# A change to a kernel

A Trainium2 kernel in raw Bass. Each change is traced through the code before it is run; then its result is given, and at the end why.

## The inputs

From the reference program:

~~~python
D_MODEL = 1024
BATCH = 1
SEQ = 256
DEPTH = 2
CHUNK = 64
Q_BLOCK = 128
N_A_LAYERS = (DEPTH + 1) // 2
N_B_LAYERS = DEPTH - N_A_LAYERS
A_HEADS = 16
A_HEAD_DIM = D_MODEL // A_HEADS
B_HEADS = 16
NOPE_DIM = 64
ROPE_DIM = 32
V_DIM = 64
Q_RANK = 768
KV_RANK = 256
ROPE_THETA = 10000.0
N_EXPERTS = 16
N_GROUPS = 4
EXPERTS_PER_GROUP = N_EXPERTS // N_GROUPS
GROUP_SCORE_TOP = 2
TOP_K = 2
D_EXPERT = 512
EPS = 1e-6
DEPTH_2 = 4
N_MIXERS = 3
N_RET = (DEPTH_2 + 2) // 3
N_MOBA = (DEPTH_2 + 1) // 3
N_DIFF = DEPTH_2 // 3
RET_HEADS = 4
RET_DK = D_MODEL // RET_HEADS
RET_DV = 2 * RET_DK
RET_CHUNK = 128
ROPE_BASE = 10000.0
ATTN_HEADS = 16
HEAD_DIM = D_MODEL // ATTN_HEADS
MOBA_BLOCK = 256
MOBA_TOPK = 3
MOBA_Q_CHUNK = 16
DIFF_HEADS = ATTN_HEADS // 2
DIFF_V_DIM = 2 * HEAD_DIM
ATTN_Q_BLOCK = 128
REL_BUCKETS = 32
REL_MAX_EXACT = REL_BUCKETS // 2
REL_MAX_DISTANCE = 1024
D_FF = 4 * D_MODEL
NEG = -1e30
_drawn_inputs = setup_inputs
def setup_inputs(seed=0):
    out = dict(first_inputs(seed))
    for name, value in second_inputs(seed + 1).items():
        if name != "x":
            out[name + "_2"] = value
    return out
def setup_inputs(seed=0):
    import zlib
    import numpy as np
    out = dict(_drawn_inputs(seed))
    spreads = {}
    factors = {'b_norm_g': 8.0,
     'b_q_norm_g': 8.0,
     'moba_q_norm_2': 8.0,
     'moba_k_norm_2': 8.0,
     'diff_q_norm_2': 8.0,
     'diff_k_norm_2': 8.0,
     'diff_subln_2': 22.395}
    for name, (base, spread) in spreads.items():
        noise = np.random.default_rng([zlib.crc32(name.encode()), seed]).standard_normal(out[name].shape)
        drawn = base * np.exp(spread * noise) if base else spread * noise
        out[name] = __import__('jax').numpy.asarray(drawn.astype(out[name].dtype))
    for name, factor in factors.items():
        out[name] = (out[name] * factor).astype(out[name].dtype)
    return out
~~~

## The kernel

This version passes the check below. Parts that the changes do not touch are left out, as marked.

~~~python
from contextlib import ExitStack
import numpy as np
import concourse.bass as bass
from concourse import mybir
F32 = mybir.dt.float32
F32R = mybir.dt.float32r
I32 = mybir.dt.int32
ALU = mybir.AluOpType
ACT = mybir.ActivationFunctionType
X = mybir.AxisListType.X
P = 128
S = 256
TB = S // P
D = 1024
KD = D // P
HEADS = 16
HD = D // HEADS
NOPE, ROPE = 64, 32
QK_B = NOPE + ROPE
Q_RANK, KV_RANK = 768, 256
CHUNK_B = 64
EXPERTS, GROUPS = 16, 4
PER_GROUP = EXPERTS // GROUPS
# ... lines 24 to 29 left out
NEG = -1e30
RAW = 6
HIGH = 3
WIN = 128
LIGHT = 3
# ... lines 35 to 57 left out
    chunked = np.where((q + P) // CHUNK_B >= c // CHUNK_B, f(0), f(NEG)).astype(f)
    ident = np.eye(P, dtype=f)
# ... lines 60 to 75 left out
    slot_of = (q + WIN * np.arange(LIGHT + 2)[None, :]).astype(f)
# ... lines 77 to 97 left out
        at = self.n.get(what, 0)
# ... lines 99 to 117 left out
def norm_plan(p, after, late=False):
    n = Phase()
    n.after, n.late = after, late
# ... lines 121 to 126 left out
    n.by_block = late
# ... lines 128 to 151 left out
    m.nth, m.order = nth, order
    m.norm = Phase()
    m.norm.after = m.norm.turned_after = p.n["update"]
    m.norm.stat, m.norm.scaled, m.norm.turn = p.stat(TB, D), p.take("scaled"), p.take("turn", 4)
    m.router, router.fill = router, p.take("fill")
    m.ranks = p.fills(1)[0]
    m.gather = p.fills(KD // 2)
    m.places = p.fills(1)[0]
    m.unit_use = [Use(p.take("use")) for _ in range(UNITS)]
    m.first = p.take("gated", UNITS)
# ... lines 162 to 170 left out
    for at, e in enumerate(order):
# ... lines 172 to 183 left out
        for _, w in m.units[at]:
            in_half[w % 2].append((at, w))
    for half in in_half:
        for i, (at, w) in enumerate(half):
# ... lines 188 to 191 left out
    for at in range(EXPERTS):
        for _, w in m.units[at]:
            if (at, w) in m.starts:
                m.needs[at, w] = filled[w % 2]
        for _, w in m.units[at]:
# ... lines 197 to 212 left out
    m.norm = norm_plan(p, p.n["update"], late=True)
    m.first, m.ready = p.take("gated", FF_PARTS), p.take("ready", FF_PARTS)
# ... lines 215 to 232 left out
    r.norm = norm_plan(p, p.n["update"], late=True)
    if j == 0:
        r.norm.turned_after = r.turned_after
# ... lines 236 to 246 left out
    a.norm = norm_plan(p, p.n["update"], late=True)
# ... lines 248 to 250 left out
    a.diff = diff
    att = attention_plan(p, (name + "_w_out_2", 0))
    if diff:
        a.o_stat = [p.stat(TB * HEADS // 4, 2 * HD) for _ in range(2)]
    a.att = att
    return a
def make_plan():
# ... lines 258 to 263 left out
    p.a_proj, p.cum = [], []
    for j in range(6):
        p.a_proj.append(p.proj("tok", "a_w_in", 0, j))
        p.cum.append(p.fills(1)[0] if j < 5 else None)
    p.take("mod", 4)
# ... lines 269 to 275 stand in the diff
    for at, k in zip((13, 14, 15), (3, 2, 2)):
        n = p.take("mod", k)
        p.moe0.evals[at] = range(n, n + k)
    p.kv_mods = p.mods(3)
    lt = p.latents = Phase()
    lt.after = p.n["update"]
# ... lines 282 to 289 left out
    p.kv_up = p.fills(3) + [Use(p.take("use"), chunk=p.kv_piece)]
# ... lines 291 to 296 left out
    p.take("mod", 4)
# ... lines 298 to 304 stand in the diff
    p.ret0 = retention_plan(p, 0)
# ... lines 306 to 308 left out
    p.diff = softmax_layer_plan(p, "diff", True)
# ... lines 310 to 313 left out
def spread(ap, axis, n):
    shape = list(ap.shape)
    return ap.unsqueeze(axis).to_broadcast(shape[:axis] + [n] + shape[axis:])
def build(nc, w, table, out, rel_scratch):
    plan = make_plan()
    ctx = ExitStack()
    with ctx:
        def sb(name, shape, dt=F32):
            return ctx.enter_context(nc.sbuf_tensor(name, shape, dt))
        def sem(name):
            return ctx.enter_context(nc.semaphore(name))
# ... lines 325 to 336 left out
        router_w = sb("router_w", [P, KD, EXPERTS])
        router_g = sb("router_g", [P, KD, EXPERTS])
        shift_row = sb("shift_row", [P, EXPERTS])
# ... lines 340 to 345 left out
        mod = sb("mod", [P, 112])
# ... lines 347 to 367 left out
        route = sb("route", [P, 10, TB * EXPERTS])
        group_order = sb("group_order", [P, GROUPS], I32)
        heavy_order = sb("heavy_order", [P, PER_GROUP], I32)
        with nc.sbuf_tensor("rounded", [P, 19 * 1024], F32R) as rounded:
# ... lines 372 to 375 left out
        ranks, place = logs[:, 0:3 * GROUPS], logs[:, 12:52]
        heavy_one, least_one, least, least_count = place[:, 32:36], logs[:, 80:84], logs[:, 84:85], logs[:, 85:86]
        in_heavy, least_marks, move, other = logs[:, 86:88], logs[:, 88:92], logs[:, 92:94], logs[:, 94:96]
        share = logs[:, 52:60].rearrange("p (b e) -> p b e", b=TB)
        slot_share = logs[:, 60:80]
        ident, upto_m = squares[:, 0:P], squares[:, P:2 * P]
        ones_col = squares[:, 2 * P - 1:2 * P]
        causal, chunked = masks[:, 0:S], masks[:, S:2 * S]
        inv_rope = small[:, 0:ROPE // 2]
        descending, ascending, after_it = (small[:, ROPE // 2 + GROUPS * i:ROPE // 2 + GROUPS * (i + 1)] for i in range(3))
        slot_of = small[:, ROPE // 2 + 3 * GROUPS:]
# ... lines 387 to 392 left out
        bias0 = work[:, 13312:15360].rearrange("p (h t) -> p h t", h=HEADS)
        bias1 = work[:, 15360:19456].rearrange("p (h t) -> p h t", h=HEADS)
# ... lines 395 to 426 left out
        for name, at, k in (("moe0", 16896, 4), ("moe1", 12288, 2)):
# ... lines 428 to 436 left out
        sel_T = rounded[:, 13568:14848].rearrange("p (w t) -> p w t", w=LIGHT + 2)
# ... lines 438 to 461 left out
        thin_high, thin_low = thin_parts[:, :, 0, :], thin_parts[:, :, 1, :]
# ... lines 463 to 468 stand in the diff
        SH1, SC1, G1, SH2, SC2, G2 = (k * KD for k in range(6))
        pairs = [ctx.enter_context(nc.psum_tensor(f"pair{i}", [P, 1024], F32)) for i in range(2)]
        Y = ctx.enter_context(nc.psum_tensor("Y", [P, 2048], F32))
        first_mods = [Y[:, 512 * i:512 * i + 4] for i in range(FIRST_MODS)]
        y_sum = Y[:, :].rearrange("p (b n) -> p b n", b=TB)
        norm_at = [512 * (k % 4) + S * (k // 4) for k in range(KD)]
        norm_ps = [Y[:, 512 * (k % 4) + S * (k // 4):512 * (k % 4) + S * (k // 4 + 1)] for k in range(KD)]
# ... lines 476 to 481 stand in the diff
        later_loaded = sem("later_loaded")
        x_loaded = sem("x_loaded")
        raw_loaded = [[sem(f"raw_loaded{i}_{q}") for q in range(2)] for i in range(RAW)]
# ... lines 485 to 488 left out
        fill_done = sem("fill_done")
# ... lines 490 to 500 left out
        first_gain = sem("first_gain")
# ... lines 502 to 513 stand in the diff
        emptied = [sem(f"emptied{i}") for i in range(2)]
# ... lines 515 to 533 left out
        users_ready = sem("users_ready")
# ... lines 535 to 540 stand in the diff
        tmp_made = sem("tmp_made")
# ... lines 542 to 555 left out
        o_taken = sem("o_taken")
# ... lines 557 to 578 left out
        def pair(use):
            return pairs[use.u % 2]
# ... lines 581 to 596 left out
        def wait_free(eng, use):
            if use.u >= 2:
                eng.wait_ge(emptied[use.u % 2], use.u // 2)
        def heads_of(area, dh=HD):
# ... lines 601 to 643 left out
        def row_blocks(name, r0, c0, at=None):
# ... lines 645 to 824 left out
        def _(pe):
# ... lines 826 to 889 left out
            def token_product(use, k_blocks=KD, n=512, other_half=None, inputs=(hT_high, hT_low), k0=0, block_ready=None):
# ... lines 891 to 894 left out
                for j in range(2):
# ... lines 896 to 899 left out
                    first = (half + 1) // 2 if half > 1 else half
# ... lines 901 to 919 left out
            def thin_product(use, other_half):
# ... lines 921 to 930 left out
                for b in range(TB):
                    ps, tokens = pair(use)[:, 512 + b * 16:512 + (b + 1) * 16], thin_sums[:, b * P:(b + 1) * P]
                    nc.tensor.matmul(ps, tokens, ident[0:32, 0:16], start=True, stop=False)
# ... lines 934 to 957 stand in the diff
                    last = nc.tensor.matmul(out[:, f:f + 1], mod_total(m)[:, f * P:(f + 1) * P], ones_col,
                                            start=True, stop=True)
                return last
            def modulation(mod_use):
                m, use = mod_use
                wait_free(pe, use)
                mod_product(m, pair(use)[:, 0:4]).then_inc(fill_done, 1)
            def modulations(ms, use):
                wait_free(pe, use)
                for i, m in enumerate(ms):
                    last = mod_product(m, pair(use)[:, 4 * i:4 * i + 4])
                last.then_inc(fill_done, 1)
            def first_modulation(m):
                mod_product(m, first_mods[m]).then_inc(modulated, 1)
# ... lines 972 to 1033 left out
            def transposes(use, src, k0, n=4, waits=None):
# ... lines 1035 to 1042 left out
                last.then_inc(fill_done, 1)
            def keep_busy(n):
                for _ in range(n):
                    nc.tensor.matmul(Y[:, 0:P], ident, upto_m, start=True, stop=True)
            def norm(n, between=None):
# ... lines 1048 to 1054 left out
                if between is not None:
# ... lines 1056 to 1068 stand in the diff
                        if b or bank >= 2:
                            turn(b, bank)
                            last = turn(b, bank + 4)
                    last.then_inc(norm_turned, 1)
# ... lines 1073 to 1084 left out
            def turn_heads(use, src, g, dh):
                wait_free(pe, use)
                ps = quads(pair(use)[:, :])
                for b in range(TB):
                    for i in range(4):
# ... lines 1090 to 1096 stand in the diff
                    if a.packed:
# ... lines 1098 to 1110 left out
                def scores(n):
                    g, qb = n // 2, n % 2
# ... lines 1113 to 1119 left out
                    last.then_inc(fill_done, 1)
                def turn_round(n):
                    qb, at = n % 2, a.unit + n
# ... lines 1123 to 1125 left out
                    for i in range(4):
                        for kb in range(qb + 1):
                            last = nc.tensor.transpose(pT_ps[:, i, kb * P:(kb + 1) * P],
                                                       probs_of(a, n)[:, i, kb * P:(kb + 1) * P], ident)
# ... lines 1130 to 1135 stand in the diff
                    for i in range(4):
                        h, at_o = 4 * g + head_at(i), head_at(i) * dv
                        v0 = (h * HD) if dv == HD else (h // 2) * dv
# ... lines 1139 to 1174 left out
            def attention_done(a):
                def wait(j):
                    pe.wait_ge(o_taken, a.unit + 4 + 4 * j)
                return wait
            def values_kept(use):
                def wait():
                    wait_emptied(pe, use)
                return wait
            def place_tokens(m):
                use = m.ranks
                ones_m = ones_col.to_broadcast([P, P])
                here = [route[:, 4, 24 + GROUPS * b:24 + GROUPS * (b + 1)] for b in range(TB)]
                wait_free(pe, use)
                pe.wait_ge(here_ready, m.nth + 1)
                counts, first, second = (pair(use)[:, GROUPS * i:GROUPS * (i + 1)] for i in range(3))
# ... lines 1190 to 1194 left out
            def gather_tokens(m):
# ... lines 1196 to 1208 left out
                for j in range(2):
                    light(j, xn_low, False).then_inc(fill_done, 1)
                for j in range(2, KD // 2):
                    wait_free(pe, m.gather[j])
                    light(j, xn_high, True)
                    light(j, xn_low, False).then_inc(fill_done, 1)
            def count_users(m):
# ... lines 1216 to 1218 left out
                counts, first, second = (Y[:, EXPERTS * i:EXPERTS * (i + 1)] for i in range(3))
# ... lines 1220 to 1223 left out
                nc.tensor.matmul(second, upto_m, users[1], start=False, stop=True).then_inc(users_counted, 1)
            def gather_heavy(m):
                pe.wait_ge(heavy_sel_ready, m.nth + 1)
                for k in range(KD):
                    ps, ks = Y[:, k * S:(k + 1) * S], slice(k * P, (k + 1) * P)
                    for b in range(TB):
                        nc.tensor.matmul(ps, xn_high[:, b, ks], sel[:, b, SLOTS:], start=(b == 0), stop=False)
# ... lines 1231 to 1256 stand in the diff
                    for q in range(2):
# ... lines 1258 to 1270 left out
                def gate_free(units):
                    for v, _ in units:
                        if v < 2:
                            wait_free(pe, m.unit_use[v])
# ... lines 1275 to 1328 left out
                for at in range(EXPERTS):
# ... lines 1330 to 1344 left out
                    if heavy:
                        down(at - 1)
                        if at in m.evals:
                            modulate(at)
# ... lines 1349 to 1356 stand in the diff
                    if at and not heavy:
                        if at == 1:
                            pe.wait_ge(tmp_made, 2 * m.nth + 2)
                        down(at - 1)
                pe.wait_ge(act_ready, m.acts + UNITS)
                pe.wait_ge(mods_taken, eval_base(m) + evals)
                last_units = m.units[EXPERTS - 1]
                turn(last_units)
                gate_rows([unit_gate(m, v) for v in (UNITS - 2, UNITS - 1)], MOD[m.nth] + G2).then_inc(gate_filled, 1)
                down(EXPERTS - 1)
                pe.wait_ge(gate_taken, m.nth + 1)
                wait_taken(pe, m, LIGHT - 1)
# ... lines 1369 to 1371 left out
                wait_taken(pe, m, LIGHT + 1)
                wait_taken(pe, m, LIGHT)
                for b in range(TB):
                    return_tokens(b, 0, range(LIGHT, LIGHT + 2))
                    return_tokens(b, 1, range(LIGHT, LIGHT + 2)).then_inc(fill_done, 1)
            def mlp(m):
                ready = norm_by_block(m.norm)
                for j in range(FF_PARTS + 1):
                    if j == 2 and m.rel is not None:
                        pe.wait_ge(rel_in_loaded, 16 * N_REL)
                        wait_free(pe, m.rel)
                        nc.tensor.matmul(pair(m.rel)[0:16, 0:S], rel_in, onehot, start=True, stop=True).then_inc(fill_done, 1)
# ... lines 1384 to 1450 left out
            for j in range(6):
                token_product(plan.a_proj[j])
                use, ones_m = plan.cum[j], ones_col.to_broadcast([P, P])
                if j == 0:
# ... lines 1455 to 1458 left out
                    nc.tensor.matmul(pair(use)[:, HEADS:2 * HEADS], upto_m, logf[:, 1, :],
                                     start=False, stop=True).then_inc(fill_done, 1)
                elif j < 5:
                    wait_free(pe, use)
                    ps = quads(pair(use)[:, :])
                    for i in range(4):
# ... lines 1465 to 1469 left out
                        last = nc.tensor.matmul(ps[:, i, P:S], f1, upto_m, start=False, stop=True)
                    last.then_inc(fill_done, 1)
# ... lines 1472 to 1481 stand in the diff
            def turn_latent(b, k):
                return nc.tensor.transpose(norm_ps[k][:, b * P:(b + 1) * P], xn[:, b, k * P:(k + 1) * P], ident)
# ... lines 1484 to 1544 left out
            def turn_keys(g):
                if g == 0:
                    pe.wait_ge(rope_keys_ready, 1)
                wait_emptied(pe, plan.kv_up[g])
                turn_heads(plan.att_b.k[g], b_k, g, QK_B)
            def b_modulation(i):
                mod_product(STAGES["b"][i], first_mods[i]).then_inc(b_modulated, 1)
# ... lines 1552 to 1561 left out
            b_modulation(3)
# ... lines 1563 to 1572 stand in the diff
                ready = norm_by_block(a.norm)
# ... lines 1574 to 1576 left out
                if a.diff:
                    def o_wait(j):
                        pe.wait_ge(o_ready, j + 1)
                    dv = 2 * HD
                else:
                    o_wait, dv = attention_done(a.att), HD
                attention(a.att, HD, q_area, k_area, v_area, qT_area, kT_area, o_area, dv, o_wait,
# ... lines 1584 to 1590 left out
        def _(se):
            links, fed = [0], [0]
            def link(ins):
                links[0] += 1
                ins.then_inc(achain, 1)
                se.wait_ge(achain, links[0])
# ... lines 1597 to 1608 left out
            def squares_of(src, dst, stat, waits=None, scales=None):
                for b in range(TB):
                    if waits is not None:
                        waits(b)
                    scale = {} if scales is None else {"scale": scales[:, b:b + 1]}
# ... lines 1614 to 1622 left out
            def norm_high(n, g, shift=None, tmp=None):
                for j, use in enumerate(n.uses):
                    wait_full(se, use)
                    ps = quads(pair(use)[:, :])
                    for i in range(4):
# ... lines 1628 to 1630 left out
                        else:
                            last = nc.scalar.activation(quads_of(tmp, j)[:, i, :], ps[:, i, :], ACT.Identity,
                                                        bias=mod[:, shift + k:shift + k + 1], scale=g[:, k:k + 1])
# ... lines 1634 to 1661 left out
            def attention(a, dh, qT, q_scale=None, o_scale=None, o=None, o_stat=None):
# ... lines 1663 to 1677 left out
                def o_squares(n):
                    g, qb = n // 2, n % 2
# ... lines 1680 to 1717 left out
            def experts(m, layer):
# ... lines 1719 to 1741 left out
                def heavy_copies():
                    se.wait_ge(heavy_gathered, m.nth + 1)
                    for j in range(2):
                        for i in range(4):
                            k = 4 * j + i
                            last = modulated_copy(heavy_tmp[:, j, i, :], Y[:, k * S:(k + 1) * S], k)
                        last.then_inc(tmp_made, 1)
# ... lines 1749 to 1768 left out
                for at in range(EXPERTS):
                    units, earlier = m.units[at], m.units[at - 1] if at else []
# ... lines 1771 to 1784 stand in the diff
                    feed(u + 5)
# ... lines 1786 to 1795 left out
                if layer:
                    wait_mod(se, STAGES["moe1"][-1], 8)
                    se.dma_start(final_gain, w["final_norm_g"].unsqueeze(0).to_broadcast([P, D])).then_inc(gain_loaded, 16)
                wait_piece(se, 2 * m.up[EXPERTS - 1] + 1)
# ... lines 1800 to 1991 left out
        def _(ve):
            links, fed, sums = [0], [0], [0]
            V = nc.vector
            def link(ins):
                links[0] += 1
                ins.then_inc(vchain, 1)
                ve.wait_ge(vchain, links[0])
            def empties(use, ins):
                ins.then_inc(emptied[use.u % 2], 1)
# ... lines 2001 to 2087 left out
            def update(last_chunk, gate=None, kept=None, ahead=4):
# ... lines 2089 to 2093 left out
                for b in range(TB):
# ... lines 2095 to 2099 left out
                    elif gate is None:
                        V.tensor_tensor(x[:, b, :], x[:, b, :], y_sum[:, b, :], ALU.add).then_inc(updated, 1)
# ... lines 2102 to 2108 stand in the diff
                    if k_scale is None:
                        empties(use, V.tensor_copy(dst, src))
# ... lines 2111 to 2115 left out
                def o_scaled(j):
                    ve.wait_ge(rs_ready, o_stat[j] + 1)
                    heads = tokpair(o)[:, :, 512 * j:512 * (j + 1)].rearrange("p b (h d) -> p b h d", d=2 * HD)
                    r = rs[:, o_stat[j] % 2, 0:8].rearrange("p (b h) -> p b h", b=TB)
                    V.tensor_tensor(heads, heads, spread(r, 3, 2 * HD), ALU.mult).then_inc(o_ready, 1)
# ... lines 2121 to 2127 left out
                    V.tensor_reduce(negmax[:, n % 3, :], s, X, ALU.max, negate=True).then_inc(max_ready, 1)
# ... lines 2129 to 2134 stand in the diff
                    heads = o_ps[n % 2][:, 0:4 * dv].rearrange("p (h d) -> p h d", h=4)
                    r = spread(recip[:, n % 2, :], 2, dv)
                    o_g = tokpair(o)[:, qb, g * 256:(g + 1) * 256]
                    if not diff:
                        V.tensor_tensor(o_g.rearrange("p (h d) -> p h d", h=4), heads, r, ALU.mult).then_inc(o_taken, 1)
                        return
                    V.tensor_tensor(diff_tmp.rearrange("p j i d -> p (j i) d"), heads, r, ALU.mult).then_inc(o_taken, 1)
                    ve.wait_ge(o_taken, a.unit + n + 1)
# ... lines 2143 to 2166 left out
            def routing(m):
                R = [route[:, k, :] for k in range(10)]
# ... lines 2169 to 2185 left out
                first, here = R[4][:, 10:12], R[4][:, 24:32]
                def by_block(ap):
                    return ap.rearrange("p (b g) -> p b g", b=TB)
# ... lines 2189 to 2193 left out
                V.tensor_tensor(by_block(here), by_block(mark), spread(first, 2, GROUPS), ALU.is_equal).then_inc(here_ready, 1)
# ... lines 2195 to 2197 left out
                link(V.tensor_tensor(fours(R[6]), fours(R[6]), spread(descending, 1, G8), ALU.mult))
                link(V.tensor_reduce(m1, fours(R[6]), X, ALU.max))
# ... lines 2200 to 2206 stand in the diff
                empties(m.ranks, V.tensor_copy(ranks[:], pair(m.ranks)[:, 0:3 * GROUPS]))
# ... lines 2208 to 2227 left out
                V.tensor_tensor(xn_low, xn, xn_high.bitcast(F32), ALU.subtract).then_inc(xn_low_made, 1)
# ... lines 2229 to 2233 left out
                V.tensor_tensor(fours(R[6]), fours(R[6]), spread(here, 2, 4), ALU.mult).then_inc(users_ready, 1)
# ... lines 2235 to 2238 left out
                link(V.tensor_tensor(R[9].rearrange("p (b e) -> p b e", b=TB), R[1].rearrange("p (b e) -> p b e", b=TB),
                                     spread(R[5][:, 18:20], 2, EXPERTS), ALU.mult))
# ... lines 2241 to 2253 stand in the diff
                                     Y[:, 0:3 * EXPERTS].rearrange("p (i g j) -> p i g j", i=3, g=GROUPS),
                                     spread(spread(heavy_one, 1, 3), 3, PER_GROUP), ALU.mult))
                link(V.tensor_reduce(chosen.rearrange("p (i j) -> p i j", i=3),
                                     counted.rearrange("p (i g j) -> p i j g", i=3, g=GROUPS), X, ALU.add))
                link(V.tensor_reduce(least_count, chosen[:, 0:4], X, ALU.min))
                link(V.scalar_tensor_tensor(least_marks, chosen[:, 0:4], least_count, descending, ALU.is_le, ALU.mult))
                link(V.tensor_reduce(least, least_marks, X, ALU.max))
                link(V.tensor_scalar(least_one, descending, least, None, ALU.is_equal))
                users4, users, is_user = R[2][:, 12:20], R[2][:, 20:22], R[2][:, 22:24]
                both, marked = R[3][:, 0:16], R[7]
                link(V.tensor_tensor(users4.rearrange("p (b j) -> p b j", b=TB), chosen[:, 4:12].rearrange("p (b j) -> p b j", b=TB),
                                     spread(least_one, 1, TB), ALU.mult))
                link(V.tensor_reduce(users, users4.rearrange("p (b j) -> p b j", b=TB), X, ALU.add))
                link(V.tensor_tensor(both.rearrange("p (g j) -> p g j", g=GROUPS), spread(heavy_one, 2, PER_GROUP),
                                     spread(least_one, 1, GROUPS), ALU.mult))
                link(V.tensor_tensor(marked.rearrange("p (b e) -> p b e", b=TB), R[6].rearrange("p (b e) -> p b e", b=TB),
                                     spread(both, 1, TB), ALU.mult))
                link(V.tensor_reduce(is_user, marked.rearrange("p (b e) -> p b e", b=TB), X, ALU.add))
                link(V.tensor_scalar(move, users, -1.0, least_count, ALU.mult, ALU.add))
                link(V.tensor_tensor(other, users, position, ALU.subtract))
                link(V.scalar_tensor_tensor(other, other, float(LIGHT * WIN - 1), move, ALU.add, ALU.subtract))
                link(V.tensor_tensor(move, move, in_heavy, ALU.mult))
                link(V.tensor_tensor(other, other, is_user, ALU.mult))
                link(V.tensor_tensor(position, position, move, ALU.add))
                link(V.tensor_tensor(position, position, other, ALU.add))
                for b in range(TB):
                    last = V.tensor_scalar(sel[:, b, SLOTS:], slots[:, SLOTS:], position[:, b:b + 1], None, ALU.is_equal)
                last.then_inc(heavy_sel_ready, 1)
                link(V.tensor_tensor(least_marks, least_one, after_it, ALU.mult))
                V.tensor_tensor(heavy_order[:, 0:3], least_marks[:, 0:3], ascending[:, 0:3], ALU.add)
                V.tensor_scalar(heavy_order[:, 3:4], least, -1.0, float(PER_GROUP), ALU.mult, ALU.add).then_inc(heavy_order_ready, 1)
                swapped, change = R[2][:, 0:8], R[2][:, 8:16]
                swapped3, change3 = (ap.rearrange("p (b j) -> p b j", b=TB) for ap in (swapped, change))
                link(V.tensor_tensor(swapped3, spread(in_heavy, 2, PER_GROUP), spread(least_one, 1, TB), ALU.mult))
                link(V.tensor_tensor(change3, spread(share[:, :, 3], 2, PER_GROUP), share, ALU.subtract))
# ... lines 2289 to 2295 stand in the diff
                                ALU.subtract).then_inc(gated_ready, 1)
            def experts(m, layer):
                if layer:
                    V.tensor_tensor(gain_b[:], cols[:, N1_G:N1_G + KD], cols[:, FINAL_G:FINAL_G + KD], ALU.mult)
                wait_emptied(ve, (plan.out_a_mods, plan.out_b_mods)[layer][1])
                V.scalar_tensor_tensor(gain[:], mod[:, MOD[layer] + SC2:MOD[layer] + SC2 + KD], 1.0,
                                       cols[:, FFN_G + layer * KD:FFN_G + (layer + 1) * KD],
# ... lines 2303 to 2310 stand in the diff
                    last = V.tensor_copy(turned_x[:, bs], Y[:, bs])
# ... lines 2312 to 2320 stand in the diff
                routing(m)
                for j, use in enumerate(m.gather):
# ... lines 2323 to 2325 left out
                    V.tensor_tensor(win_low[:, ks, :], win_tmp[:, j % 2], win_high[:, ks, :].bitcast(F32),
# ... lines 2327 to 2340 stand in the diff
                    link(V.tensor_copy(hT_high[:, ks, :], heavy_tmp[:, j]))
                    V.tensor_tensor(hT_low[:, ks, :], heavy_tmp[:, j], hT_high[:, ks, :].bitcast(F32),
                                    ALU.subtract).then_inc(win_ready, 1)
                def gated_lows(units):
                    for v, _ in units:
                        ve.wait_ge(gated_high_made, m.first + v + 1)
# ... lines 2347 to 2349 left out
                        wait_emptied(ve, m.unit_use[v])
# ... lines 2351 to 2357 left out
                def y_low(wn, src):
                    ve.wait_ge(y_high_made, m.high_nth[wn] + 1)
# ... lines 2360 to 2386 left out
                for at in range(EXPERTS):
# ... lines 2388 to 2413 left out
                        one_half()
# ... lines 2415 to 2425 stand in the diff
                        feed(2 * m.down[at - 1] + 5)
# ... lines 2427 to 2608 left out
            for j in range(6):
# ... lines 2610 to 2620 left out
                if j < 5:
# ... lines 2622 to 2628 stand in the diff
            experts(plan.moe0, 0)
# ... lines 2630 to 2632 left out
            ve.wait_ge(mods_taken, len(plan.moe0.evals))
# ... lines 2634 to 2638 left out
            def latent_inputs(i, k, n):
# ... lines 2640 to 2643 left out
                V.tensor_tensor(parts[1][:, ks, :], t, parts[0][:, ks, :].bitcast(F32),
                                ALU.subtract).then_inc(latent_input, 1)
# ... lines 2646 to 2715 left out
            b_taken(2)
# ... lines 2717 to 2723 stand in the diff
            experts(plan.moe1, 1)
            retention(plan.ret0, 0)
            mlp(plan.mlp0, 0)
            def softmax_layer(a, nth, layer):
# ... lines 2728 to 2744 left out
                attention(a.att, P, kT_area, o_area, HD ** -0.5,
                          lambda g, qb: relbias[:, 4 * g:4 * g + 4, P:S] if qb == 0 else relbias[:, 4 * g:4 * g + 4, :],
                          k_scale=head_gain[:, 2 * nth + 1:2 * nth + 2], diff=a.diff,
                          o_stat=a.o_stat if a.diff else None)
# ... lines 2749 to 2775 left out
~~~

## The check

Each version is built for the chip and then run in the instruction-level simulator with its race detector on. The run must end, and the outputs must be finite and agree with the reference within bounds. A version can fail by a data race, a semaphore race, a deadlock, NaN or inf, wrong values, a read of memory that it has not written, or a refusal by the build. The simulator fills memory that was never written with NaN and refuses most reads of bytes that still belong to an earlier tile.

## Change 1, to the kernel above

~~~diff
--- before.py
+++ after.py
@@ -269,7 +269,7 @@
     p.att_a = attention_plan(p, ("a_w_o", 0), held=True)
     router = Use(p.take("use"))
     p.out_a_mods = p.mods_together(2)
-    p.moe0 = experts_plan(p, 0, 0, list(range(EXPERTS)), router)
+    p.moe0 = experts_plan(p, 0, 0, list(range(12)) + [15, 12, 13, 14], router)
     halves = [(n, h) for n in STAGES["moe0"] for h in range(2)]
     for at, (first, last) in zip(range(LIGHT * PER_GROUP, EXPERTS), ((0, 4), (4, 9), (9, 14), (14, 20))):
         p.moe0.halves[at] = halves[first:last]
@@ -298,7 +298,7 @@
     p.att_b = attention_plan(p, ("b_w_o", 0), packed=False, held=True, k=keys)
     router = Use(p.take("use"))
     p.out_b_mods = p.mods_together(2)
-    p.moe1 = experts_plan(p, 1, 1, [0, 1, 2, 3, 12, 4, 5, 6, 7, 13, 8, 9, 10, 11, 14, 15], router)
+    p.moe1 = experts_plan(p, 1, 1, [0, 1, 2, 3, 12, 4, 5, 6, 7, 13, 8, 9, 10, 11, 15, 14], router)
     p.moe1.halves[14] = [(n, h) for n in STAGES["moe1"] for h in range(2)]
     n = p.take("mod", 2)
     p.moe1.evals[15] = range(n, n + 2)
@@ -463,6 +463,7 @@
         thin_sums = work[0:2 * EXPERTS, 2048:2048 + S]
         thin = route[:, 0:4, :].rearrange("p k (j n) -> p (k j) n", j=2)
         turned_x = work[:, 2048:4096]
+        turned_logits = route[0:EXPERTS, 2:10, :].rearrange("p k n -> p (k n)")
         A_G, KV_G, B_G, FFN_G, N1_G, N2_G, C_IN, BQ_G, LAT_G, FINAL_G = 0, 8, 16, 24, 40, 72, 104, 112, 118, 120
         MOD_B = P
         MOD = {0: 0, "kv": 48, 1: 64}
@@ -476,6 +477,7 @@
         cq_ps = [Y[:, S * k:S * (k + 1)] for k in range(Q_RANK // P)]
         pT_ps = Y[:, 0:1024].rearrange("p (h t) -> p h t", h=4)
         o_ps = [Y[:, 1024:1536], Y[:, 1536:2048]]
+        shift_ps = o_ps[1][:, 256:256 + EXPERTS]
         rows_loaded = sem("rows_loaded")
         c_loaded = sem("c_loaded")
         const_loaded = sem("const_loaded")
@@ -502,12 +504,13 @@
         ffn_gain = sem("ffn_gain")
         thin_summed = sem("thin_summed")
         thin_copied = sem("thin_copied")
-        shift_done = sem("shift_done")
         router_ready = sem("router_ready")
         xn_low_made = sem("xn_low_made")
         x_lower_copied = sem("x_lower_copied")
         x_upper_copied = sem("x_upper_copied")
         logits_ready = sem("logits_ready")
+        logits_copied = sem("logits_copied")
+        logits_turned = sem("logits_turned")
         gate_filled = sem("gate_filled")
         gate_taken = sem("gate_taken")
         y_added = sem("y_added")
@@ -535,6 +538,9 @@
         users_counted = sem("users_counted")
         heavy_order_ready = sem("heavy_order_ready")
         heavy_sel_ready = sem("heavy_sel_ready")
+        shares_swapped = sem("shares_swapped")
+        places_summed = sem("places_summed")
+        places_kept = sem("places_kept")
         share_ready = sem("share_ready")
         xn_high_made = sem("xn_high_made")
         heavy_gathered = sem("heavy_gathered")
@@ -934,24 +940,26 @@
                     last = nc.tensor.matmul(ps, tokens, ident[0:32, 16:32], start=False, stop=True)
                 last.then_inc(fill_done, 1)
             def shift_product(m):
-                wait_free(pe, m.router)
                 pe.wait_ge(later_loaded, 16 * N_LATER)
                 for k in range(KD):
                     at = MOD[m.nth] + SH2 + k
-                    last = nc.tensor.matmul(pair(m.router)[:, 512:512 + EXPERTS], mod[:, at:at + 1].to_broadcast([P, P]),
-                                            router_w[:, k, :], start=(k == 0), stop=(k == KD - 1))
-                last.then_inc(shift_done, 1)
+                    nc.tensor.matmul(shift_ps, mod[:, at:at + 1].to_broadcast([P, P]),
+                                     router_w[:, k, :], start=(k == 0), stop=(k == KD - 1))
             def route_product(m):
                 blocks = [k for bank in range(4) for k in (bank, bank + 4)]
                 pe.wait_ge(router_ready, m.nth + 1)
                 for i, k in enumerate(blocks):
                     if i % 2 == 0:
                         pe.wait_ge(x_lower_copied if k < 2 else x_upper_copied, 2 * m.nth + k % 2 + 1)
-                    for b in range(TB):
-                        last = nc.tensor.matmul(pair(m.router)[:, b * EXPERTS:(b + 1) * EXPERTS],
-                                                turned_x[:, norm_at[k] + b * P:norm_at[k] + (b + 1) * P], router_g[:, k, :],
-                                                start=(i == 0 and b == 0), stop=(i == KD - 1 and b == TB - 1))
+                    last = nc.tensor.matmul(pair(m.router)[0:EXPERTS, 0:S], router_g[:, k, :],
+                                            turned_x[:, norm_at[k]:norm_at[k] + S], start=(i == 0), stop=(i == KD - 1))
                 last.then_inc(fill_done, 1)
+                keep_busy(2)
+                pe.wait_ge(logits_copied, m.nth + 1)
+                for b in range(TB):
+                    last = nc.tensor.transpose(pair(m.router)[:, 544 + b * EXPERTS:544 + (b + 1) * EXPERTS],
+                                               turned_logits[:, b * P:(b + 1) * P], ident[0:EXPERTS, 0:EXPERTS])
+                last.then_inc(logits_turned, 1)
             def mod_product(m, out):
                 wait_mod(pe, m, 8)
                 for f in range(4):
@@ -1056,13 +1064,27 @@
                     between()
                 wait_emptied(pe, n.uses[0])
                 return n.uses[1]
-            def turn_x(n):
+            def scale_rows_between(m, mods, use):
+                def first():
+                    wait_free(pe, use)
+                    mod_product(mods[0], pair(use)[:, 0:4])
+                def second():
+                    wait_free(pe, m.router)
+                    for _ in range(2):
+                        nc.tensor.matmul(pair(m.router)[:, 512:512 + P], ident, upto_m, start=True, stop=True)
+                    mod_product(mods[1], pair(use)[:, 4:8]).then_inc(fill_done, 1)
+                return first, second
+            def turn_x(n, first=None, second=None):
                 def turn(b, k):
                     return nc.tensor.transpose(norm_ps[k][:, b * P:(b + 1) * P], x[:, b, k * P:(k + 1) * P], ident)
+                if first is not None:
+                    first()
                 pe.wait_ge(updated, TB * (n.turned_after - 1) + 1)
                 for bank in range(2):
                     turn(0, bank)
                     turn(0, bank + 4)
+                if second is not None:
+                    second()
                 pe.wait_ge(updated, TB * n.turned_after)
                 for bank in range(4):
                     for b in range(TB):
@@ -1090,7 +1112,7 @@
                         last = nc.tensor.transpose(ps[0:dh, i, b * P:(b + 1) * P],
                                                    heads_of(src, dh)[:, b, 4 * g + i, :], ident)
                 last.then_inc(fill_done, 1)
-            def attention(a, dh, q, k, v, qT, kT, o, dv, o_wait, v_wait, gate_at=None, q_wait=None):
+            def attention(a, dh, q, k, v, qT, kT, o, dv, o_wait, v_wait, gate_at=None, q_wait=None, router_of=None):
                 def turn_inputs(j):
                     if q_wait is not None:
                         q_wait(j)
@@ -1130,6 +1152,9 @@
                     last.then_inc(pT_done, 1)
                 def weigh(n):
                     g, qb, at = n // 2, n % 2, a.unit + n
+                    if n == 7 and router_of is not None:
+                        pe.wait_ge(o_taken, at - 1)
+                        shift_product(router_of)
                     pe.wait_ge(pT_ready, at + 1)
                     if at >= 2:
                         pe.wait_ge(o_taken, at - 1)
@@ -1231,26 +1256,34 @@
                         last = nc.tensor.matmul(ps, xn_low[:, b, ks], sel[:, b, SLOTS:],
                                                 start=False, stop=(b == TB - 1))
                 last.then_inc(heavy_gathered, 1)
-                use = m.places
-                wait_free(pe, use)
-                pe.wait_ge(share_ready, m.nth + 1)
-                for b in range(TB):
-                    nc.tensor.matmul(pair(use)[:, b * P:(b + 1) * P], place[:, 38 + b:39 + b].to_broadcast([P, P]), ident,
-                                     start=True, stop=True)
-                for w in range(LIGHT + 2):
+            def shares_of(out, windows):
+                for w in windows:
                     for b in range(TB):
-                        last = nc.tensor.matmul(pair(use)[:, 512 + 4 * w:512 + 4 * w + 4],
+                        last = nc.tensor.matmul(out[:, 4 * w:4 * w + 4],
                                                 sel[:, b, w * WIN:(w + 1) * WIN].bitcast(F32), share[:, b, :],
                                                 start=(b == 0), stop=(b == TB - 1))
-                last.then_inc(fill_done, 1)
-            def experts(m):
-                turn_x(m.norm)
+                return last
+            def light_shares(m):
+                wait_free(pe, m.places)
+                pe.wait_ge(share_ready, m.nth + 1)
+                shares_of(pair(m.places)[:, 512:1024], range(LIGHT)).then_inc(fill_done, 1)
+            def all_places(m):
+                out = pair(m.unit_use[2])
+                wait_free(pe, m.unit_use[2])
+                pe.wait_ge(shares_swapped, m.nth + 1)
+                for b in range(TB):
+                    nc.tensor.matmul(out[:, 512 + b * P:512 + (b + 1) * P], place[:, 38 + b:39 + b].to_broadcast([P, P]), ident,
+                                     start=True, stop=True)
+                shares_of(out[:, 768:1024], range(LIGHT, LIGHT + 2)).then_inc(places_summed, 1)
+            def experts(m, mods, mods_use):
+                turn_x(m.norm, *scale_rows_between(m, mods, mods_use))
                 route_product(m)
                 keep_busy(8)
                 place_tokens(m)
                 keep_busy(10)
                 gather_tokens(m)
                 count_users(m)
+                light_shares(m)
                 def into_hidden(c, out, units, h):
                     s = 2 * c + h
                     high, low = high_piece(s, 4, 512), low_piece(s, 4, 512)
@@ -1349,8 +1382,10 @@
                             evals += 1
                     elif at and not follows_heavy:
                         turn(earlier)
-                    if at == 0:
+                    if at == 1:
                         gather_heavy(m)
+                    elif at == 2:
+                        pe.wait_ge(places_kept, m.nth + 1)
                     up_free(units)
                     into_hidden(m.up[at], unit_up, units, 0)
                     into_hidden(m.up[at], unit_up, units, 1)
@@ -1472,10 +1507,8 @@
                 if j >= 2:
                     mod_product(STAGES["a"][j - 2], first_mods[j - 2]).then_inc(a_modulated, 1)
             attention(plan.att_a, HD, q_area, k_area, v_area, qT_area, kT_area, o_area, HD,
-                      attention_done(plan.att_a), values_kept(plan.a_proj[5]), MOD[0] + G1)
-            shift_product(plan.moe0)
-            modulations(*plan.out_a_mods)
-            experts(plan.moe0)
+                      attention_done(plan.att_a), values_kept(plan.a_proj[5]), MOD[0] + G1, router_of=plan.moe0)
+            experts(plan.moe0, *plan.out_a_mods)
             for mod_use in plan.kv_mods:
                 modulation(mod_use)
             lt = plan.latents
@@ -1563,10 +1596,8 @@
             def queries_turned(j):
                 pe.wait_ge(queries_ready, j + 1)
             attention(plan.att_b, QK_B, b_q, b_k, b_v, b_qT, b_kT, b_o, HD,
-                      attention_done(plan.att_b), values_kept(plan.kv_up[-1]), MOD[1] + G1, queries_turned)
-            shift_product(plan.moe1)
-            modulations(*plan.out_b_mods)
-            experts(plan.moe1)
+                      attention_done(plan.att_b), values_kept(plan.kv_up[-1]), MOD[1] + G1, queries_turned, router_of=plan.moe1)
+            experts(plan.moe1, *plan.out_b_mods)
             retention(plan.ret0)
             mlp(plan.mlp0)
             def softmax_layer(a, nth, mlp_plan_):
@@ -1771,14 +1802,14 @@
                     heavy, g, u = m.heavy[at], 2 * m.gate[at], 2 * m.up[at]
                     at_once = heavy or at > 0 and m.heavy[at - 1]
                     feed(g + 4)
-                    if at == 0:
-                        heavy_copies()
                     if at_once:
                         gated_highs(earlier)
                     feed(g + 5)
                     if not at_once:
                         gated_highs(earlier)
                     gate_acts(units, g + 1)
+                    if at == 1:
+                        heavy_copies()
                     if heavy:
                         feed(2 * m.down[at - 1] + 5)
                         y_highs(at - 1, range(LIGHT))
@@ -2102,7 +2133,7 @@
                     else:
                         link(V.tensor_tensor(xn[:, b, :], gates[:, gate, :], y_sum[:, b, :], ALU.mult))
                         V.tensor_tensor(x[:, b, :], x[:, b, :], xn[:, b, :], ALU.add).then_inc(updated, 1)
-            def attention(a, dh, kT, o, scale, bias, k_scale=None, diff=False, o_stat=None, mods=()):
+            def attention(a, dh, kT, o, scale, bias, k_scale=None, diff=False, o_stat=None, mods=(), shift=False):
                 def keys(use, j):
                     wait_full(ve, use)
                     src, dst = quads(pair(use)[:, :])[0:dh], quads_of(kT, j)[0:dh]
@@ -2129,6 +2160,8 @@
                 def finish(n):
                     g, qb = n // 2, n % 2
                     ve.wait_ge(pv_done, a.unit + n + 1)
+                    if shift and n == 7:
+                        V.tensor_copy(shift_row[:], shift_ps)
                     link(V.reciprocal(recip[:, n % 2, :].rearrange("p (i j) -> p i j", i=2),
                                       expsum[:, n % 3, :].rearrange("p (j i) -> p i j", i=2)))
                     dv = 2 * HD if diff else HD
@@ -2200,7 +2233,6 @@
                 link(V.tensor_tensor(fours(R[6]), fours(R[6]), spread(m1, 2, 4), ALU.is_equal))
                 link(V.scalar_tensor_tensor(R[7], R[6], NEG, sel_, ALU.mult, ALU.add))
                 link(V.tensor_reduce(m2, fours(R[7]), X, ALU.max))
-                in_heavy4 = R[3][:, 16:24]
                 lead, firsts, spare, late_ones = place[:, 0:1], place[:, 4:8], place[:, 8:12], place[:, 12:16]
                 own, base, spots, position = place[:, 16:20], place[:, 20:24], place[:, 24:32], place[:, 38:40]
                 wait_full(ve, m.ranks)
@@ -2241,13 +2273,15 @@
                 for b in range(TB):
                     last = V.tensor_reduce(share[:, b, :], R[9][:, b * EXPERTS:(b + 1) * EXPERTS].rearrange(
                         "p (g e) -> p e g", e=PER_GROUP), X, ALU.add)
-                link(last)
+                last.then_inc(share_ready, 1)
+            def order_heavy(m):
+                R = [route[:, k, :] for k in range(10)]
+                position, lead, here, in_heavy4 = place[:, 38:40], place[:, 0:1], R[4][:, 24:32], R[3][:, 16:24]
+                def by_block(ap):
+                    return ap.rearrange("p (b g) -> p b g", b=TB)
                 link(V.tensor_scalar(heavy_one, descending, lead, None, ALU.is_equal))
                 link(V.tensor_tensor(by_block(in_heavy4), by_block(here), spread(heavy_one, 1, TB), ALU.mult))
                 link(V.tensor_reduce(in_heavy, by_block(in_heavy4), X, ALU.add))
-            def order_heavy(m):
-                R = [route[:, k, :] for k in range(10)]
-                position = place[:, 38:40]
                 counted, chosen = route[:, 7:9, :].rearrange("p k n -> p (k n)")[:, 0:3 * EXPERTS], R[2][:, 0:12]
                 ve.wait_ge(users_counted, m.nth + 1)
                 link(V.tensor_tensor(counted.rearrange("p (i g j) -> p i g j", i=3, g=GROUPS),
@@ -2289,7 +2323,7 @@
                 link(V.tensor_tensor(change, change, swapped, ALU.mult))
                 link(V.tensor_tensor(share, share, change3, ALU.add))
                 link(V.tensor_reduce(R[2][:, 16:18], change3, X, ALU.add))
-                V.tensor_tensor(share[:, :, 3], share[:, :, 3], R[2][:, 16:18], ALU.subtract).then_inc(share_ready, 1)
+                V.tensor_tensor(share[:, :, 3], share[:, :, 3], R[2][:, 16:18], ALU.subtract).then_inc(shares_swapped, 1)
             def gated_low_of(at):
                 ve.wait_ge(gated_high_made, at + 1)
                 V.tensor_tensor(gated_low[:, at % 2], prod[:], gated_high[:, at % 2].bitcast(F32),
@@ -2303,8 +2337,6 @@
                                        ALU.add, ALU.mult).then_inc(ffn_gain, 1)
                 ve.wait_ge(ffn_gain, m.nth + 1)
                 V.tensor_tensor(router_g[:], router_w[:], spread(gain[:, :], 2, EXPERTS), ALU.mult).then_inc(router_ready, 1)
-                ve.wait_ge(shift_done, m.nth + 1)
-                link(V.tensor_copy(shift_row[:], pair(m.router)[:, 512:512 + EXPERTS]))
                 for bank in range(2):
                     bs = slice(512 * bank, 512 * (bank + 1))
                     ve.wait_ge(norm_turned, m.norm.turn + bank + 1)
@@ -2312,9 +2344,11 @@
                     last.then_inc(x_lower_copied, 1)
                 scale_rows(m.norm)
                 wait_full(ve, m.router)
+                V.tensor_copy(turned_logits, pair(m.router)[0:EXPERTS, 0:S]).then_inc(logits_copied, 1)
+                ve.wait_ge(logits_turned, m.nth + 1)
                 for b in range(TB):
                     last = V.scalar_tensor_tensor(route[:, 0, b * EXPERTS:(b + 1) * EXPERTS],
-                                                  pair(m.router)[:, b * EXPERTS:(b + 1) * EXPERTS],
+                                                  pair(m.router)[:, 544 + b * EXPERTS:544 + (b + 1) * EXPERTS],
                                                   rs[:, m.norm.stat % 2, b:b + 1], shift_row[:], ALU.mult, ALU.add)
                 last.then_inc(logits_ready, 1)
                 wait_emptied(ve, m.router)
@@ -2327,14 +2361,19 @@
                                     ALU.subtract).then_inc(win_ready, 1)
                     if j:
                         feed(2 * m.gate[0] + j)
-                order_heavy(m)
                 use = m.places
                 wait_full(ve, use)
-                V.tensor_copy(slot_share[:], pair(use)[:, 512:512 + (LIGHT + 2) * PER_GROUP])
-                for wn in range(LIGHT + 2):
-                    last = V.tensor_scalar(sel_T[:, wn, :], pair(use)[:, 0:S], slot_of[:, wn:wn + 1], None, ALU.is_equal)
-                empties(use, last)
+                empties(use, V.tensor_copy(slot_share[:, 0:LIGHT * PER_GROUP], pair(use)[:, 512:512 + LIGHT * PER_GROUP]))
                 wait_emptied(ve, use)
+                def keep_places():
+                    ve.wait_ge(places_summed, m.nth + 1)
+                    out = pair(m.unit_use[2])
+                    V.tensor_copy(slot_share[:, LIGHT * PER_GROUP:(LIGHT + 2) * PER_GROUP],
+                                  out[:, 768 + LIGHT * PER_GROUP:768 + (LIGHT + 2) * PER_GROUP])
+                    for wn in range(LIGHT + 2):
+                        last = V.tensor_scalar(sel_T[:, wn, :], out[:, 512:512 + S], slot_of[:, wn:wn + 1], None, ALU.is_equal)
+                    last.then_inc(places_kept, 1)
+                    ve.wait_ge(places_kept, m.nth + 1)
                 def heavy_parts(j):
                     ve.wait_ge(tmp_made, 2 * m.nth + 1 + j)
                     ks = slice(4 * j, 4 * j + 4)
@@ -2415,11 +2454,15 @@
                     else:
                         if not at_once:
                             gated_lows(earlier)
+                        if at == 0:
+                            order_heavy(m)
+                        elif at == 2:
+                            keep_places()
                         feed(u + 4)
                     products(at)
                     feed(u + 5)
-                    if at < 2:
-                        heavy_parts(at)
+                    if at in (1, 2):
+                        heavy_parts(at - 1)
                     if at < EXPERTS - 1:
                         one_half()
                     if at and not heavy:
@@ -2622,7 +2665,7 @@
                     feed(2 * c + 5)
             link(taken(3))
             attention(plan.att_a, P, kT_area, o_area, HD ** -0.5,
-                      lambda g, qb: (bias0, bias1)[qb][:, 4 * g:4 * g + 4, :], mods=plan.out_a_mods[0])
+                      lambda g, qb: (bias0, bias1)[qb][:, 4 * g:4 * g + 4, :], mods=plan.out_a_mods[0], shift=True)
             feed(2 * plan.att_a.wo[1] + plan.att_a.ahead)
             update(plan.att_a.wo[1], 0, ahead=plan.att_a.ahead)
             mods_taken_together(*plan.out_a_mods)
@@ -2717,7 +2760,7 @@
             link(b_taken(3))
             feed(2 * plan.uq[2].chunk + 4)
             attention(plan.att_b, QK_B, b_kT, b_o, QK_B ** -0.5,
-                      lambda g, qb: spread(chunked[:, P:S] if qb == 0 else chunked, 1, 4), mods=plan.out_b_mods[0])
+                      lambda g, qb: spread(chunked[:, P:S] if qb == 0 else chunked, 1, 4), mods=plan.out_b_mods[0], shift=True)
             feed(2 * plan.att_b.wo[1] + plan.att_b.ahead)
             update(plan.att_b.wo[1], 0, ahead=plan.att_b.ahead)
             mods_taken_together(*plan.out_b_mods)
~~~

### Trace

1. Hunks in order.
- Plan: the `moe0` order becomes 0..11, 15, 12, 13, 14; the `moe1` order swaps its last two.
- Views: `turned_logits` is `route[0:16, 2:10, :]`, 256 columns. `shift_ps` is `o_ps[1][:, 256:272]`, so Y columns 1792 to 1807, bank 3.
- Semaphores: `shift_done` goes; `logits_copied`, `logits_turned`, `shares_swapped`, `places_summed` and `places_kept` arrive.
- `shift_product` writes `shift_ps`. `route_product` writes `[0:16, 0:256]`, then transposes into pair columns 544 to 575.
- `turn_x` gains two callbacks that compute the modulations, with filler matmuls in the router pair.
- PE `attention` calls `shift_product` at n == 7.
- `gather_heavy` loses its places tail. `shares_of`, `light_shares` and `all_places` are defined.
- The PE expert loop runs `gather_heavy` at 1 and waits on `places_kept` at 2.
- Both calls to `experts` on PE now pass the mods.
- ScalarE: `heavy_copies` moves to at == 1.
- VectorE: `shift_row` is copied in `finish(7)`; `share_ready` moves into `routing`; the heavy-group calculation moves into `order_heavy`; `keep_places` is new; `order_heavy` runs at at == 0 and `heavy_parts` at 1 and 2.

2. Does the new order list break a unit? The lines that turn order into weights and windows (162 to 191) are left out. Both lists remain permutations of 0..15, which is as far as the print goes.

3. Does `shift_product` overwrite a live output? At n = 7, PE waits `o_taken >= unit + 6`, so finishes 0 to 5 are over, including n = 5, the last reader of `o_ps[1]`. With dv = 64 the heads use columns 0 to 255 and shift uses 256 to 271. The Trainium skill's PSUM page says that a `first_mm` matmul clears written bits for its bank, not data; the shift sum is complete before `weigh(7)` starts its groups, and its data stays. The inputs `mod[SH2..]` come from VectorE's `taken(2)` and `link(taken(3))` (or `b_taken(2)` and `b_taken(3)`) before attention, so the same `o_taken` wait orders them. `router_w` has the `later_loaded` wait.

4. Is `shift_ps` read in time? `finish(7)` waits `pv_done >= unit + 8`, copies, and only then issues the operation that increments `o_taken` to unit + 8. `attention_done` waits for unit + 4 + 4 = unit + 8 at j = 1. A Y write into bank 3 before that would already collide with the head outputs, which are read by a later instruction of the same `finish(7)`. Removing `shift_done` loses no order: the copy is now earlier on VectorE, with links after it.

5. Are the fill counts still in order? `router` takes its use r, `mods_together` takes use r + 1 and its fill, then `experts_plan` takes the router's fill. PE increments `fill_done` for the mods in `second()` and for the router in `route_product`. VectorE waits for the mods after `update`. `second()` needs `updated` for block 0 and the release of use r - 2, both earlier on VectorE. No cycle appears here.

6. Are the router operands legal and ordered? `lhsT` is [128, 16] and `rhs` is [128, 256], giving [16, 256] in one bank. VectorE copies it from PSUM to SBUF fp32; PE waits `logits_copied`; each transpose takes [16, 128] with a 16 by 16 identity and gives [128, 16]. VectorE waits `logits_turned` before row 0 of `route` is written and before routing reuses rows 2 to 9. `keep_busy(2)` writes Y bank 0 after all four copies of x have been waited for.

7. Is `share` read by PE while it is altered? `routing` increments `share_ready`; `light_shares` reads light windows 0 to 2 and signals the fill; VectorE does `wait_full(ve, use)` for `m.places` before the loop reaches `order_heavy`. The swap of `share` therefore follows that read. `lead`, `here` and `in_heavy` were last touched in `routing`, with links.

8. First trips of the expert loop. At at = 0, VectorE runs `order_heavy(m)`, ends with `then_inc(shares_swapped, 1)`, and has incremented `heavy_sel_ready`. At at = 1, PE runs `gather_heavy(m)` on `heavy_sel_ready`, ScalarE copies Y after `heavy_gathered`, and VectorE runs `heavy_parts(0)` after `tmp_made`. PE waits for both copies before `down(0)`. The left-out inner lines may add waits, but these printed ones are consistent.

9. At at = 2, who meets the waits? VectorE calls `keep_places()`, whose first line is `ve.wait_ge(places_summed, m.nth + 1)`, value 1 for moe0. PE does `pe.wait_ge(places_kept, m.nth + 1)`, also value 1. `places_kept` is incremented only inside `keep_places`, after the first wait. `places_summed` is incremented only by `shares_of(out[:, 768:1024], range(LIGHT, LIGHT + 2)).then_inc(places_summed, 1)` inside `all_places`.

10. Where is `all_places(m)` called? The new `gather_heavy` ends at `heavy_gathered`. The sequence in `experts` before the loop is turn, route, busy, place, busy, gather, count, `light_shares(m)`. The loop hunk has `if at == 1: gather_heavy(m)` and `elif at == 2: pe.wait_ge(places_kept, ...)`. None calls it.

11. Could a hidden line call it? The hunk headed `-1231,26 +1256,34` adds up to 26 and 34 printed lines, and the loop hunk to 8 and 10. The next headers move by +33 and then +35, as those counts require, so nothing added lies between. Lines left out are unchanged, and the name is new with this diff. The definition is never used, and no matmul ever forms the places or the heavy shares.

12. Is the at = 2 branch reached? In both orders position 2 is light: the first non-light entry is at position 12 in moe0 and 4 in moe1. VectorE therefore takes the `else` branch and stops in `keep_places`; PE stops before `up_free(units)` of expert 2. ScalarE then runs out of filled units. Nothing else touches `places_summed`.

13. Weighing. The router, shift and modulation moves close on printed waits. The wait for `places_summed >= 1` has no increment anywhere on any engine, so it stalls on every schedule at the third expert of the first MoE layer. Possible races in left-out lines are only possible, while this is certain. The forecast is a deadlock: VectorE waits for sums that PE never issues, and PE waits for `places_kept` from VectorE.

Verdict before the run: it deadlocks (chance of passing: 3 in 100).

### Result

The version deadlocked.

~~~text
DeadlockException: Deadlock detected!
simulate(): machine quiescent with 11 timeline(s) still parked — deadlock:
  Core 0: DVE is stuck at I-20755 (TensorCopy, kernel.py:2371): places_summed (Sem182) is 0 and must be >= 1. Nothing found on this core adds to it.
  Core 0: ACT is stuck at I-16629 (EventSemaphore, just before kernel.py:1635): high_done (Sem120) is 28 and must be >= 29. PE I-3605 (Matmult, kernel.py:1296) would add 1, but comes 8 instructions after I-3596, where PE is stuck; 421 more instructions would add to it.
  Core 0: SP is stuck at I-281 (DMACopy, kernel.py:728): piece_done (Sem119) is 28 and must be >= 29. PE I-3610 (Matmult, kernel.py:1301) would add 1, but comes 12 instructions after I-3596, where PE is stuck; 421 more instructions would add to it.
  Core 0: PL is stuck at I-2229 (DMACopy, kernel.py:778): piece_done (Sem119) is 28 and must be >= 87. PE I-3610 (Matmult, kernel.py:1301) would add 1, but comes 12 instructions after I-3596, where PE is stuck; 421 more instructions would add to it.
  C
~~~

## Trying a fix

Steps 9 to 12 found it: DVE I-20755 holds at `places_summed` (Sem182), 0 against 1, because `all_places(m)` has no caller; PE I-3596 and the ACT, SP and PL counts are its wake. The call belongs after `down(0)`, before expert 2.

~~~diff
--- before.py
+++ after.py
@@ -1394,4 +1394,6 @@
                             pe.wait_ge(tmp_made, 2 * m.nth + 2)
                         down(at - 1)
+                        if at == 1:
+                            all_places(m)
                 pe.wait_ge(act_ready, m.acts + UNITS)
                 pe.wait_ge(mods_taken, eval_base(m) + evals)
~~~

The call increments `places_summed` once per layer, before PE's wait on `places_kept`. Its own waits need `order_heavy` and unit 0's release, likely given by VectorE without any later PE work. The writes lie in pair columns 512 to 787, likely unit 2's up half, which `up_free` follows after `places_kept`. The left-out unit layout, and readers of the later `sel_T`, could hide a second fault; passing is more likely than not. Chance of passing: 78 in 100.

The patched version passed the check.

The run confirms, in the simulator only (the patched version was not run on a chip), that the missing call was the fault. It cures: the places and heavy-share matmuls now run. The patch gives up no part of the change, and the printed code shows no other new wait without an increment. The try rested on left-out lines for VectorE's release of unit 0, unit 2's up half and the readers of `sel_T`; the run found no fault there in the simulator, but the printed code does not show why. The moved hunks passed only together, so none is proven alone.

## Why change 1 failed

The rule comes from the code and the message: a wait needs an increment that is issued, and defining the function that carries it issues nothing. Before the change, the places and shares products stood at the end of `gather_heavy`, which PE did call, and `fill_done` announced them to `wait_full(ve, use)`. The Trainium skill's page on debugging hangs names unsatisfiable semaphore waits as a cause, so a chip would hang too (not run).

The trace in hindsight. The trace's forecast was right. Steps 9 to 11 decided it: one wait, one increment, no call, with the hunk counts excluding a hidden added call.

Step 7 is false in "`lead`, `here` and `in_heavy` were last touched in `routing`": the change moves the write of `in_heavy` into `order_heavy`.

Step 12 is false in "ScalarE then runs out of filled units": ACT is parked on `high_done`, 28 of 29.

Steps 2 and 8 leaned on left-out lines. The failing run does not settle the new expert orders past the stall. The patched version settles them, and the moved shift and router work, for the simulator only.

To carry over. For each wait that a change adds or moves, find the increments that bring it to its count, and then the calls that issue them, on whichever engine, ahead of any wait there that depends on the first one.
